# A change to a kernel

A Trainium2 kernel in Tile. Each change is traced through the code before it is run; then its result is given, and at the end why.

## The inputs

From the reference program:

~~~python
D_MODEL = 2048
BATCH = 1
SEQ = 256
DEPTH = 1
RET_H = 4
RET_DK = 256
RET_DV = 256
RET_W = RET_H * RET_DK
HG_H = 8
HG_DK = 128
HG_DV = 128
HG_W = HG_H * HG_DK
CHUNK = 128
IN_SIZES = [RET_W] * 4 + [HG_W] * 4 + [D_MODEL] * 2
IN_COLS = sum(IN_SIZES)
D_FF = 5632
CONV_W = 3
ROPE_BASE = 10000.0
NORM_EPS = 1e-6
HEAD_EPS = 1e-5
kernel_name = "hybrid_retention_hgrn2_convffn_adaln"
_drawn_inputs = setup_inputs
def setup_inputs(seed: int = 0) -> dict:
    key = jax.random.key(seed)
    ks = jax.random.split(key, 20)
    f32 = jnp.float32
    L = DEPTH
    nrm = lambda k, shape, scale: jax.random.normal(k, shape, f32) * scale
    x = nrm(ks[0], (BATCH, SEQ, D_MODEL), 1.0)
    c = nrm(ks[1], (BATCH, D_MODEL), 1.0)
    offset = jax.random.randint(ks[2], (BATCH, 1), 0, 1024, dtype=jnp.int32)
    positions = offset + jnp.arange(SEQ, dtype=jnp.int32)[None, :]
    return {
        "x": x,
        "c": c,
        "positions": positions,
        "w_ada": nrm(ks[3], (L, D_MODEL, 6 * D_MODEL), D_MODEL ** -0.5),
        "b_ada": nrm(ks[4], (L, 6 * D_MODEL), 0.01),
        "g_norm1": 1.0 + nrm(ks[5], (L, D_MODEL), 0.01),
        "w_in": nrm(ks[6], (L, D_MODEL, IN_COLS), D_MODEL ** -0.5),
        "w_ret_o": nrm(ks[7], (L, RET_H * RET_DV, D_MODEL), (RET_H * RET_DV) ** -0.5),
        "w_hg_o": nrm(ks[8], (L, HG_H * HG_DV, D_MODEL), (HG_H * HG_DV) ** -0.5),
        "w_out": nrm(ks[9], (L, D_MODEL, D_MODEL), D_MODEL ** -0.5),
        "hg_lb": nrm(ks[10], (L + 1, HG_W), 1.0),
        "g_norm2": 1.0 + nrm(ks[11], (L, D_MODEL), 0.01),
        "w_up": nrm(ks[12], (L, D_MODEL, 2 * D_FF), D_MODEL ** -0.5),
        "conv_w": nrm(ks[13], (L, CONV_W, 2 * D_FF), CONV_W ** -0.5),
        "conv_b": nrm(ks[14], (L, 2 * D_FF), 0.01),
        "w_down": nrm(ks[15], (L, D_FF, D_MODEL), D_FF ** -0.5),
        "g_final": 1.0 + nrm(ks[16], (D_MODEL,), 0.01),
    }
def setup_inputs(seed=0):
    import zlib
    import numpy as np
    out = dict(_drawn_inputs(seed))
    spreads = {}
    factors = {'b_ada': 3.334,
     'g_norm1': 8.0,
     'hg_lb': 3.11,
     'g_norm2': 8.0,
     'conv_b': 8.0,
     'g_final': 5.79}
    for name, (base, spread) in spreads.items():
        noise = np.random.default_rng([zlib.crc32(name.encode()), seed]).standard_normal(out[name].shape)
        drawn = base * np.exp(spread * noise) if base else spread * noise
        out[name] = __import__('jax').numpy.asarray(drawn.astype(out[name].dtype))
    for name, factor in factors.items():
        out[name] = (out[name] * factor).astype(out[name].dtype)
    return out
~~~

## The kernel

This version passes the check below. Parts that the changes do not touch are left out, as marked.

~~~python
import math
from collections import deque
from contextlib import ExitStack
from itertools import chain
import numpy as np
import concourse.bass as bass
import concourse.tile as tile
from concourse import mybir
from concourse._compat import with_exitstack
F32 = mybir.dt.float32
F32R = mybir.dt.float32r
BF16 = mybir.dt.bfloat16
I32 = mybir.dt.int32
AF = mybir.ActivationFunctionType
ALU = mybir.AluOpType
P = 128
D = 2048
T = 256
NT = T // P
KT = D // P
RH, RD = 4, 256
HH, HD = 8, 128
W1 = 1024
FF = 5632
FT = FF // P
G = 512
NORM_EPS = 1e-6
HEAD_EPS = 1e-5
FIRST = 4
RESIDENT = 2
ADA_EVERY = 11
LAG = 1
NOSYNC = mybir.DependencyInfo(mybir.DependencyClass.NoSync, mybir.DependencyReason.DATA)
SMALL = 70
C_RQ, C_RK, C_RV, C_RG, C_HQ, C_HF, C_HI, C_HG = (i * W1 for i in range(8))
C_GA, C_GB = 8 * W1, 8 * W1 + D
ATT = (C_HF, C_HF + G, C_HQ, C_HQ + G, C_HI, C_HI + G, C_RQ, C_RQ + G, C_RK, C_RK + G, C_RV, C_RV + G)
ROWS = (C_HI, C_HI + G, C_RV, C_RV + G)
GW = 2 * G
LEVELS = (64, 32, 16, 8, 4, 2, 1)
TWO_PI = 2.0 * math.pi
def _two_pi_parts():
    a = np.float32(6.28125)
    b = np.float32(round((TWO_PI - float(a)) * 2**18) / 2**18)
    c = np.float32(TWO_PI - float(a) - float(b))
    return float(a), float(b), float(c)
class Kernel:
    def __init__(self, ctx, tc, a):
        self.tc, self.nc, self.a = tc, tc.nc, a
        self.consts = ctx.enter_context(tc.tile_pool(name="consts", bufs=1))
        self.wp = ctx.enter_context(tc.tile_pool(name="wp", bufs=1))
        self.sb = ctx.enter_context(tc.tile_pool(name="sb", bufs=1))
        self.ps = ctx.enter_context(tc.tile_pool(name="ps", bufs=1, space=bass.MemoryType.PSUM))
        self.dram = ctx.enter_context(tc.tile_pool(name="dram", bufs=1, space=bass.MemoryType.DRAM))
        self.back = [deque(), deque()]
        self.rate = [0.0, 0.0]
        self.credit = [0.0, 0.0]
        self.n = 0
        self.ordered = True
    def blk(self, shape, dtype=F32, name="b"):
        self.n += 1
        return self.sb.tile(shape, dtype, name=f"{name}_{self.n}", tag="k4", bufs=27)
    def s2(self, shape, dtype=F32, name="m"):
        self.n += 1
        return self.sb.tile(shape, dtype, name=f"{name}_{self.n}", tag="k2", bufs=5)
    def s1(self, shape, dtype=F32, name="h"):
        self.n += 1
        return self.sb.tile(shape, dtype, name=f"{name}_{self.n}", tag="k1", bufs=7)
    def small(self, shape, dtype=F32, name="s", bufs=3):
        self.n += 1
        return self.sb.tile(shape, dtype, name=f"{name}_{self.n}", tag=name, bufs=bufs)
    def pg(self):
        self.n += 1
        t = self.ps.tile([P, 2, G], F32, name=f"pg_{self.n}", tag="pg", bufs=2)
        return [t[:, 0, :], t[:, 1, :], t]
    def po(self):
        self.n += 1
        return self.ps.tile([P, G], F32, name=f"po_{self.n}", tag="po", bufs=4)
    def po2(self):
        return [self.po(), self.po(), None]
    def parts(self, ps, rows):
        w = 1 if rows else 2
        if ps[2] is not None:
            z = ps[2]
            return [(slice(0, 2 * w), z if rows else z.rearrange("p u (j t) -> p (u j) t", j=2))]
        return [(slice(u * w, (u + 1) * w), ps[u].rearrange("p (j t) -> p j t", j=w)) for u in range(2)]
    def start(self, gen, q=0):
        self.back[q].append(gen)
        return gen
    def pace(self, q, us, steps):
        self.rate[q] = us / steps
        self.credit[q] = 0.0
    def turn(self, q):
        try:
            return next(self.back[q][0])
        except StopIteration:
            self.back[q].popleft()
            return 0.0
    def pump(self, part=1.0):
        for q in (1, 0):
            if not self.back[q]:
                self.credit[q] = 0.0
                continue
            self.credit[q] += self.rate[q] * part
            while self.back[q] and self.credit[q] > 0:
                us = self.turn(q)
                if us is None:
                    self.credit[q] = 0.0
                else:
                    self.credit[q] -= us
    def pin(self, ins):
        if self.ordered:
            self.tc.keep_in_program_order(ins)
        return ins
    def finish(self, *gens):
        for q in (1, 0):
            while any(g is b for b in self.back[q] for g in gens):
                self.turn(q)
    def load(self, src, m, w):
        self.n += 1
        raw = self.wp.tile([P, m, w], F32, name=f"raw_{self.n}", tag="raw", bufs=12)
        self.pin(self.nc.sync.dma_start(out=raw, in_=src))
        return raw
    def upper(self, src, m, w, gain=None):
        raw = self.load(src, m, w)
        if gain is not None:
            self.pin(self.nc.vector.tensor_tensor(raw, raw, gain[:, None, :].to_broadcast([P, m, w]), ALU.mult))
        self.n += 1
        wh = self.wp.tile([P, m, w], F32R, name=f"wh_{self.n}", tag="wh", bufs=4)
        wl = self.wp.tile([P, m, w], F32R, name=f"wl_{self.n}", tag="wl", bufs=4)
        self.pin(self.nc.scalar.activation(wh, raw, AF.Copy))
        return raw, wh, wl
    def rest(self, parts):
        raw, wh, wl = parts
        self.last = self.nc.vector.tensor_tensor(wl, raw, wh.bitcast(F32), ALU.subtract)
        self.pin(self.last)
        return wh, wl
    def pieces(self, src, kts, gain=None):
        uppers = []
        for k in range(0, kts, 2):
            m = min(2, kts - k)
            while len(uppers) <= k // 2 + (gain is not None) and 2 * len(uppers) < kts:
                at = 2 * len(uppers)
                z = min(2, kts - at)
                uppers.append(self.upper(src[:, at : at + z, :], z, G, gain))
            wh, wl = self.rest(uppers[k // 2])
            uppers[k // 2] = None
            yield [(k + j, wh[:, j, :], wl[:, j, :]) for j in range(m)]
    def mm_rows(self, ps, act, wh, wl, first, last, tiles=range(NT)):
        nc = self.nc
        for t in tiles:
            hi = act[:, t * P : (t + 1) * P]
            lo = act[:, T + t * P : T + (t + 1) * P]
            nc.tensor.matmul(ps[t], lhsT=hi, rhs=wh, start=first, stop=False)
            nc.tensor.matmul(ps[t], lhsT=hi, rhs=wl, start=False, stop=False)
            nc.tensor.matmul(ps[t], lhsT=lo, rhs=wh, start=False, stop=last)
    def mm_cols(self, ps, act, wh, wl, first, last):
        nc = self.nc
        hi, lo = act[:, :T], act[:, T:]
        for j in range(4):
            cs = slice(j * P, (j + 1) * P)
            opens = first and j % 2 == 0
            out = ps[j // 2][:, j % 2 * T : (j % 2 + 1) * T]
            nc.tensor.matmul(out, lhsT=wh[:, cs], rhs=hi, start=opens, stop=False, skip_group_check=True)
            nc.tensor.matmul(out, lhsT=wh[:, cs], rhs=lo, start=False, stop=False, skip_group_check=True)
            nc.tensor.matmul(out, lhsT=wl[:, cs], rhs=hi, start=False, stop=last, skip_group_check=True)
    def products(self, mm, ps, src, act, k0, kts, hold=0, first=True, last=True, gain=None):
        held = []
        for step in self.pieces(src[:, k0 : k0 + kts, :], kts, gain):
            for kt, wh, wl in step:
                if kt >= kts - hold:
                    held.append((kt, wh, wl))
                else:
                    mm(ps, act(k0 + kt), wh, wl, first and kt == 0, last and kt == kts - 1)
            self.pump(len(step) / 2)
        for t in range(NT if held else 0):
            for kt, wh, wl in held:
                mm(ps, act(k0 + kt), wh, wl, kt == 0, kt == kts - 1, [t])
        return ps
    def rows(self, src, act, k0=0, kts=KT, ps=None):
        return self.parts(self.products(self.mm_rows, ps or self.pg(), src, act, k0, kts), True)
    def put_split(self, dst, src):
        nc = self.nc
        nc.scalar.activation(dst[:, :, :T], src, AF.Copy)
        nc.vector.tensor_tensor(dst[:, :, T:], src, dst[:, :, :T].bitcast(F32), ALU.subtract)
    def constants(self):
        nc, a, c = self.nc, self.a, self.consts
        self.ones = c.tile([P, P], F32, name="ones")
        nc.vector.memset(self.ones, 1.0)
        self.eps1 = c.tile([P, 1], F32, name="eps1")
        nc.vector.memset(self.eps1, NORM_EPS)
        self.eps2 = c.tile([P, 1], F32, name="eps2")
        nc.vector.memset(self.eps2, HEAD_EPS)
        self.halfpi = c.tile([P, 1], F32, name="halfpi")
        nc.vector.memset(self.halfpi, math.pi / 2)
        self.silu = []
        self.sc = c.tile([P, D + 1], F32, name="sc")
        nc.vector.memset(self.sc[:, D:], 1.0)
        rows = [self.blk([1, GW], name="crow") for _ in range(2)]
        for u, row in enumerate(rows):
            nc.scalar.dma_start(out=row, in_=a["c"][:, u * GW : (u + 1) * GW])
        self.small_loads(nc.scalar, ("ident", "gn1"))
        for u in range(4):
            at = slice(u * G, (u + 1) * G)
            ps = self.po()
            nc.tensor.matmul(ps, lhsT=self.ones[0:1, :], rhs=rows[u // 2][:, u % 2 * G : (u % 2 + 1) * G], start=True, stop=True)
            self.silu.append((self.sc[:, at], ps))
    def small_loads(self, engine, names):
        for name in names:
            ap = self.a[name]
            t = self.consts.tile(list(ap.shape), ap.dtype, name=name)
            self.tc.keep_in_program_order(engine.dma_start(out=t, in_=ap))
            setattr(self, name, t)
    def rstd(self, ss, n, eps, cols, name="rs"):
        nc = self.nc
        r = self.small([P, cols], name=name)
        nc.scalar.activation(r, ss, AF.Sqrt, bias=eps, scale=1.0 / n)
        nc.vector.reciprocal(r, r)
        return r
    def load_x(self):
        out = [self.blk([P, 4, T], name="xT") for _ in range(4)]
        for i, z in enumerate(out):
            self.pin(self.nc.sync.dma_start(out=z, in_=self.a["xT"][:, 4 * i : 4 * i + 4, :]))
        return out
    def load_rows(self, j):
        z = self.blk([P, NT, G], name="xr")
        self.nc.sync.dma_start(out=z, in_=self.a["xR"][:, :, j * G : (j + 1) * G])
        return z
    def token_rstd(self, parts):
        nc = self.nc
        ps = self.po()[:, :NT]
        for i, z in enumerate(parts):
            for t in range(NT):
                nc.tensor.matmul(
                    ps[:, t : t + 1],
                    lhsT=z[:, t * P : (t + 1) * P],
                    rhs=self.ones[:, 0:1],
                    start=i == t == 0,
                    stop=i == len(parts) - 1,
                    skip_group_check=True,
                )
        q = self.small([P, NT], name="rq")
        nc.scalar.activation(q, ps, AF.Sqrt, bias=self.eps1, scale=1.0 / D)
        self.pin(nc.vector.reciprocal(q, q))
        ps = self.po()[:, :T]
        for t in range(NT):
            nc.tensor.matmul(ps[:, t * P : (t + 1) * P], lhsT=q[:, t : t + 1].to_broadcast([P, P]), rhs=self.ident, start=True, stop=True)
        return ps
    def sqrt_table(self):
        z = self.small([P, 1], name="warm")
        self.tc.keep_in_program_order(self.nc.scalar.activation(z, self.eps1, AF.Sqrt))
    def norm_x(self):
# ... lines 253 to 269 left out
        return parts
    def modulated(self, dst, x, k, sc, sh):
        act = self.nc.scalar.activation
        h = self.s1([P, T], name="h")
        self.pin(act(dst[:, :T], x, AF.Identity, bias=sh[:, k : k + 1], scale=sc[:, k : k + 1]))
        if k == 0:
            self.pin(self.nc.vector.tensor_scalar(h, x, sc[:, k : k + 1], sh[:, k : k + 1], ALU.mult, ALU.add))
        else:
            self.pin(act(h, x, AF.Identity, bias=sh[:, k : k + 1], scale=sc[:, k : k + 1]))
        self.pin(self.nc.vector.tensor_tensor(dst[:, T:], h, dst[:, :T].bitcast(F32), ALU.subtract))
    def turn_rows(self, ps, x, k, diag, t):
        for i in range(2):
            cols = slice((k + i) % 4 * P, ((k + i) % 4 + 1) * P)
            at = slice((NT * i + t) * P, (NT * i + t + 1) * P)
            self.pin(self.nc.tensor.matmul(ps[:, at], lhsT=x[k // 4][:, t, cols], rhs=diag[:, t, :], start=True, stop=True))
    def scaled(self, x, rs):
        z = self.s2([P, NT, 2 * P], name="xs")
        self.pin(self.nc.scalar.activation(z[:, 0, :], x[:, 0, :], AF.Copy, scale=rs[0]))
        self.pin(self.nc.vector.tensor_scalar(z[:, 1, :], x[:, 1, :], rs[1], None, ALU.mult))
        return z
    def turn_scaled(self, ps, z):
        for t in range(NT):
            for i in range(2):
                at = slice((NT * i + t) * P, (NT * i + t + 1) * P)
                self.pin(self.nc.tensor.transpose(ps[:, at], z[:, t, i * P : (i + 1) * P], self.ident))
    def modulated_half(self, ps, k, sc, sh, t):
        z = ps.rearrange("p (j t) -> p j t", j=2)
        h = self.s1([P, 2, P], name="hh")
        for i in range(2):
            j = k + i
            src = z[:, i, t * P : (t + 1) * P]
            if i == 1 and k + t == 0:
                self.pin(self.nc.vector.tensor_scalar(h[:, i, :], src, sc[:, j : j + 1], sh[:, j : j + 1], ALU.mult, ALU.add))
            else:
                self.pin(self.nc.scalar.activation(h[:, i, :], src, AF.Identity, bias=sh[:, j : j + 1], scale=sc[:, j : j + 1]))
        return h
    def split_half(self, dst, h, t, apart=False):
        nc = self.nc
        for i in (slice(0, 1), slice(1, 2)) if apart else (slice(0, 2),):
            hi, lo = [dst[:, i, u * T + t * P : u * T + (t + 1) * P] for u in range(2)]
            self.pin(nc.vector.tensor_copy(hi, h[:, i, :]))
            self.pin(nc.vector.tensor_tensor(lo, h[:, i, :], hi.bitcast(F32), ALU.subtract))
    def modulated2(self, dst, ps, k, sc, sh):
        nc = self.nc
        z = ps.rearrange("p (j t) -> p j t", j=2)
        hs = [self.s1([P, T], name="h") for _ in range(2)]
        for i, h in enumerate(hs):
            j = k + i
            self.pin(nc.scalar.activation(h, z[:, i, :], AF.Identity, bias=sh[:, j : j + 1], scale=sc[:, j : j + 1]))
        for i, h in enumerate(hs):
            self.pin(nc.vector.tensor_copy(dst[:, i, :T], h))
            self.pin(nc.vector.tensor_tensor(dst[:, i, T:], h, dst[:, i, :T].bitcast(F32), ALU.subtract))
    def times(self, k, n, r):
        x = self.xT[k // 4][:, k % 4 : k % 4 + n, :]
        ins = self.nc.vector.tensor_tensor(x, x, r[:, None, :].to_broadcast([P, n, T]), ALU.mult)
        self.pin(ins)
        return ins
    def ada_dot(self, src):
        nc = self.nc
        part = self.small([P, 2], name="dot", bufs=6)
        for u, w in enumerate((GW, D + 1 - GW)):
            raw = self.load(src[:, u * GW : u * GW + w], 1, w)
            dot = self.pin(nc.vector.scalar_tensor_tensor(raw[:, 0, :], raw[:, 0, :], 1.0, self.sc[:, u * GW : u * GW + w], ALU.mult, ALU.mult, accum_out=part[:, u : u + 1]))
            if not self.ordered:
                self.tc.add_manual_dep(dot.ins, self.last.ins.name, NOSYNC, reason="behind the weights traced ahead of it")
            yield 1.15
        return part
    def scale_shift(self, name, k, sc, sh, gn):
        act = self.nc.scalar.activation
        kk = slice(k, k + 1)
        part = yield from self.ada_dot(self.a[name][k, 0])
        self.pin(act(sc[:, kk], part[:, 0:1], AF.Identity, bias=part[:, 1:2]))
        self.pin(act(sc[:, kk], gn[:, kk], AF.Identity, bias=gn[:, kk], scale=sc[:, kk]))
        part = yield from self.ada_dot(self.a[name][k, 1])
        self.pin(act(sh[:, kk], part[:, 0:1], AF.Identity, bias=part[:, 1:2]))
    def gate_cols(self, name):
        gate = self.consts.tile([P, KT], F32, name=name)
        for k in range(KT):
            kk = slice(k, k + 1)
            part = yield from self.ada_dot(self.a[name][k])
            self.nc.scalar.activation(gate[:, kk], part[:, 0:1], AF.Identity, bias=part[:, 1:2])
        self.gate[name] = gate
    def gate_row(self, name):
        ps = self.po()[:KT, :P]
        self.nc.tensor.transpose(ps, self.gate[name], self.ident)
        piece = self.s1([KT, P], name="gr")
        self.nc.scalar.activation(piece, ps, AF.Copy)
        row = self.dram.tile([1, D], F32, name=f"{name}_row")
        self.nc.sync.dma_start(out=row.rearrange("o (k p) -> k (o p)", p=P), in_=piece)
        self.gate[name] = row
    def row(self, src, j, name):
        g = self.s2([P, G], name=name)
        self.nc.sync.dma_start(out=g, in_=src[:, j * G : (j + 1) * G].to_broadcast([P, G]))
        return g
    def ada2(self):
        for k in range(KT):
            yield from self.scale_shift("ada2", k, self.sc2, self.sh2, self.gn2)
    def trig(self):
        nc, c = self.nc, self.consts
        self.cos = c.tile([P, T], F32, name="cos")
        self.sin = c.tile([P, T], F32, name="sin")
# ... lines 371 to 376 left out
        magic = 12582912.0
        nc.vector.tensor_scalar(n, ang, 1.0 / TWO_PI, magic, ALU.mult, ALU.add)
        nc.vector.tensor_scalar(n, n, magic, None, ALU.subtract)
        yield 1.0
        for part in _two_pi_parts():
            nc.vector.scalar_tensor_tensor(ang, n, -part, ang, ALU.mult, ALU.add)
        nc.vector.tensor_scalar(ang, ang, 3.1415925, -3.1415925, ALU.min, ALU.max)
        nc.scalar.activation(n, ang, AF.Abs)
        nc.scalar.activation(self.sin, ang, AF.Sin)
        nc.scalar.activation(self.cos, n, AF.Sin, bias=self.halfpi, scale=-1.0)
        yield 1.3
    def lower_bound(self):
        nc, c = self.nc, self.consts
        self.lb = c.tile([P, HH], F32, name="lb")
        self.lb1 = c.tile([P, HH], F32, name="lb1")
# ... lines 392 to 396 left out
        nc.scalar.activation(e, e, AF.Exp)
        nc.vector.tensor_tensor(m, e[:, 0, :], e[:, 1, :], ALU.add)
        nc.vector.reciprocal(m, m)
        nc.vector.tensor_tensor(self.lb, e[:, 0, :], m, ALU.mult)
        nc.vector.tensor_scalar(self.lb1, self.lb, -1.0, 1.0, ALU.mult, ALU.add)
        yield 1.0
    def to_T(self, src, b):
        ps = self.po()
        for j in range(2):
            for t in range(NT):
                self.nc.tensor.transpose(ps[:, (2 * j + t) * P : (2 * j + t + 1) * P], src[:, t, (b + j) * P : (b + j + 1) * P], self.ident)
        return ps.rearrange("p (j t) -> p j t", j=2)
    def masked(self, at, lev, n, ps):
        shape = [P, 8, 4, 16 // n, n]
        dst = at.rearrange("p h (c z b u n) -> p (h c) z b u n", c=2, z=4, u=2, n=n)[:, :, :, :, 1, :]
        msk = self.lmask[:, lev, :].rearrange("p (z b n) -> p z b n", z=4, n=n)[:, None].to_broadcast(shape)
        src = ps.rearrange("p j (b n) -> p j b n", n=n)[:, :, None].to_broadcast(shape)
        self.nc.vector.copy_predicated(dst, msk, src)
    def hgrn(self, hb, hf, hq, v, gates):
        nc = self.nc
        f = self.blk([P, 4, T], name="f")
        k = self.blk([P, 4, T], name="k")
        b = self.blk([P, 4, T], name="b")
        nc.scalar.activation(f, hf, AF.Sigmoid)
        yield 3.0
        for h in range(4):
            g = slice(4 * hb + h, 4 * hb + h + 1)
            nc.scalar.activation(f[:, h, :], f[:, h, :], AF.Identity, bias=self.lb[:, g], scale=self.lb1[:, g])
            if h % 2:
                yield 1.0
        nc.scalar.activation(k, f, AF.Identity, bias=self.ones[:, 0:1], scale=-1.0)
        yield 1.0
        nc.vector.tensor_scalar(f, f, 2.0**-116, None, ALU.max)
        nc.scalar.activation(f, f, AF.Sqrt)
        yield 3.3
        nc.scalar.activation(f, f, AF.Ln)
        yield 3.3
        for h in range(4):
            for c in range(2):
                x = slice(c * P, (c + 1) * P)
                nc.vector.tensor_tensor_scan(b[:, h, x], self.ones, f[:, h, x], 0.0, ALU.mult, ALU.add)
            yield 0.7
        f = None
        q = self.blk([P, 4, T], name="q")
        nc.scalar.activation(q, hq, AF.Silu)
        yield 2.0
        at = self.blk([P, 4, T], name="at")
        nc.gpsimd.memset(at, 0.0)
        ke = self.s2([P, 4, P], name="ke")
        qe = self.s2([P, 4, P], name="qe")
        nc.scalar.activation(qe, b[:, :, P:], AF.Exp, scale=2.0)
        nc.vector.tensor_tensor(qe, qe, q[:, :, P:], ALU.mult)
        nc.vector.tensor_tensor(ke, b[:, :, P - 1 : P].to_broadcast([P, 4, P]), b[:, :, :P], ALU.subtract)
        nc.scalar.activation(ke, ke, AF.Exp, scale=2.0)
        nc.vector.tensor_tensor(ke, ke, k[:, :, :P], ALU.mult)
        yield 1.8
        ps = self.po()
        for h in range(4):
            nc.tensor.matmul(ps[:, h * P : (h + 1) * P], lhsT=ke[:, h, :], rhs=qe[:, h, :], start=True, stop=True)
        a01 = self.s2([P, 4, P], name="a01")
        nc.scalar.activation(a01, ps.rearrange("p (h t) -> p h t", h=4), AF.Copy)
        ps = self.po()
        for j in range(8):
            c, h = j // 4, j % 4
            for z in range(c * P, (c + 1) * P, 32):
                nc.tensor.matmul(ps[z % P : z % P + 32, j * 32 : (j + 1) * 32], lhsT=k[:, h, z : z + 32], rhs=q[:, h, z : z + 32], start=True, stop=True)
        for c in range(2):
            dst = at[:, :, c * P : (c + 1) * P].rearrange("p h (z x) -> p h z x", x=32)
            msk = self.ident.bitcast(I32).rearrange("p (z x) -> p z x", x=32)[:, None].to_broadcast([P, 4, 4, 32])
            src = ps[:, 4 * c * 32 : 4 * (c + 1) * 32].rearrange("p (h x) -> p h x", h=4)[:, :, None, :].to_broadcast([P, 4, 4, 32])
            nc.vector.copy_predicated(dst, msk, src)
            yield 0.7
        kt = self.blk([P, 4, T], name="kt")
        nc.gpsimd.memset(kt, 0.0)
        for lev, n in enumerate(LEVELS[:-2]):
            def halves(z):
                return z.rearrange("p h (b n) -> p (h b) n", n=2 * n)
            bb, qq, kk, kd = halves(b), halves(q), halves(k), halves(kt)
            e = halves(self.blk([P, 4, T], name="e"))
            nc.vector.tensor_tensor(e, bb, bb[:, :, n - 1 : n].to_broadcast([P, 2 * T // n, 2 * n]), ALU.subtract)
            eq = self.s2([P, 2 * T], name="eq")
# ... lines 478 to 485 left out
            for h in range(4):
                for c in range(2):
                    j = 2 * h + c
                    if n >= 32:
                        for z in range(0, P, 2 * n):
                            cols = slice(j * 64 + z // 2, j * 64 + z // 2 + n)
                            at_z = z + c * n
                            nc.tensor.matmul(ps[at_z : at_z + n, h * n : (h + 1) * n], lhsT=kt[:, h, c * P + z : c * P + z + n], rhs=eq[:, cols], start=True, stop=True)
                        continue
                    for z in range(0, P, 32):
                        q16 = slice(j * 64 + z // 2, j * 64 + z // 2 + 16)
                        nc.tensor.matmul(ps[z : z + 32, j * 16 : (j + 1) * 16], lhsT=kt[:, h, c * P + z : c * P + z + 32], rhs=eq[:, q16], start=True, stop=True)
            if n >= 32:
                for z in range(0, P, 2 * n):
                    for c in range(2):
                        dst = at[z : z + n, :, c * P + z + n : c * P + z + 2 * n]
                        src = ps[z + c * n : z + (c + 1) * n, : 4 * n]
                        nc.scalar.activation(dst, src.rearrange("p (h t) -> p h t", h=4), AF.Copy)
                yield 0.1
                continue
            self.masked(at, lev, n, ps[:, : 8 * 16].rearrange("p (j x) -> p j x", j=8))
            yield 0.7
        def fours(z):
            return z.rearrange("p h (c b n) -> p (h c) b n", c=2, n=4)
        bb, qq, kk, kd = fours(b), fours(q), fours(k), fours(kt)
        e = fours(self.blk([P, 4, T], name="e"))
        nc.vector.tensor_tensor(e, bb, bb[:, :, :, 1:2].to_broadcast([P, 8, 32, 4]), ALU.subtract)
        eq = self.blk([P, 8, P], name="eq2")
        eqv = eq.rearrange("p j (l b n) -> p j l b n", l=2, n=2)
        nc.scalar.activation(eqv[:, :, 0], e[:, :, :, 2:], AF.Exp, scale=2.0)
# ... lines 516 to 519 left out
        nc.scalar.activation(e3, e3, AF.Exp, scale=2.0)
        nc.scalar.activation(eqv[:, :, 1, :, 0], qq[:, :, :, 1], AF.Copy)
        nc.scalar.activation(kd[:, :, :, 2], kk[:, :, :, 2], AF.Copy)
        nc.vector.tensor_tensor(eqv[:, :, 0], eqv[:, :, 0], qq[:, :, :, 2:], ALU.mult)
        nc.vector.tensor_tensor(kd[:, :, :, :2], e[:, :, :, :2], kk[:, :, :, :2], ALU.mult)
        yield 1.5
        nc.vector.tensor_tensor(eqv[:, :, 1, :, 1], e3, qq[:, :, :, 3], ALU.mult)
        ps = self.po()
# ... lines 528 to 563 left out
    def rope(self, src):
        nc = self.nc
        tmp = self.blk([P, 4, T], name="rtmp")
        cos, sin = (z[:, None, :].to_broadcast([P, 4, T]) for z in (self.cos, self.sin))
        nc.vector.tensor_tensor(tmp, src, sin, ALU.mult)
        yield 1.1
        nc.vector.tensor_tensor(src, src, cos, ALU.mult)
        yield 1.1
        s, t = (z.rearrange("p (h u) t -> p h u t", u=2) for z in (src, tmp))
        nc.vector.tensor_tensor(s[:, :, 0, :], s[:, :, 0, :], t[:, :, 1, :], ALU.subtract)
        nc.vector.tensor_tensor(s[:, :, 1, :], s[:, :, 1, :], t[:, :, 0, :], ALU.add)
        yield 1.2
    def retention(self, hb, rq, rk, v, gates):
        nc = self.nc
        yield from self.rope(rq)
# ... lines 579 to 615 left out
    def gated(self, o, gate):
        if gate is not None:
            self.nc.vector.tensor_tensor(o, o, gate, ALU.mult)
            yield 1.1
        out = []
        for b in range(0, 4, 2):
            og = self.blk([P, 2, 2 * T], F32R, name="og")
            self.put_split(og, self.to_T(o, b))
            out.append(og)
            yield 0.8
        return out
    def run(self):
# ... lines 628 to 632 left out
        s1 = c.tile([P, KT], F32, name="s1")
        t1 = c.tile([P, KT], F32, name="t1")
        self.sc2 = c.tile([P, KT], F32, name="sc2")
        self.sh2 = c.tile([P, KT], F32, name="sh2")
        self.oh, self.orr = [None, None], [None, None]
        hT = [None] * 8
        def act(k):
            return hT[k // 2][:, k % 2, :]
        def ada1(k):
            if k > 0 and k % 2 == 0:
                ins = self.times(k, 2, rx_sb)
                self.tc.add_manual_dep(ins.ins, self.last.ins.name, NOSYNC, reason="behind the weights traced ahead of it")
            yield from self.scale_shift("ada1", k, s1, t1, self.gn1)
            if k % 2 == 0:
                hT[k // 2] = self.blk([P, 2, 2 * T], F32R, name="hT")
            self.modulated(act(k), self.xT[k // 4][:, k % 4, :], k, s1, t1)
            yield 0.7
        accs = [self.blk([P, NT, G] if c0 in ROWS else [P, 4, T], name="p") for c0 in ATT]
        done = [0] * len(ATT)
        mms = [self.mm_rows if c0 in ROWS else self.mm_cols for c0 in ATT]
        def take(g, ps, fresh):
            for at, z in self.parts(ps, ATT[g] in ROWS):
                dst = accs[g][:, at, :]
                if fresh:
                    nc.scalar.activation(dst, z, AF.Copy)
                else:
                    nc.vector.tensor_tensor(dst, dst, z, ALU.add)
        ada = [ada1(k) for k in range(KT)]
        for _ in range(3):
            next(ada[0])
        rx = self.token_rstd(parts)
        rx_sb = c.tile([P, T], F32, name="rx_sb")
        ps = [self.po2(), self.po2(), self.pg(), self.pg()][:FIRST]
        for k in range(2):
            for i in range(4 if k else 1):
                if k and i == 1:
                    self.times(k, 1, rx)
                next(ada[k])
# ... lines 671 to 674 left out
            rests = [self.rest(z) for z in uppers[:ahead]]
            for _ in ada[k]:
                pass
            for g in range(FIRST):
                if g >= ahead:
                    rests.append(self.rest(uppers[g] if g < len(uppers) else self.upper(a["wa"][g][:, k : k + 1, :], 1, G)))
                wh, wl = rests[g]
                if k == g == 0:
                    self.pin(nc.scalar.activation(rx_sb, rx, AF.Copy))
                mms[g](ps[g], act(k), wh[:, 0, :], wl[:, 0, :], k == 0, k == 1 and g >= RESIDENT)
        for _ in range(2):
            next(ada[2])
        self.ordered = False
        for gen in ada[2:]:
            self.start(gen, 1)
        for g in range(FIRST):
            done[g] = 2
            if g >= RESIDENT:
                take(g, ps[g], True)
        self.pace(1, 4, ADA_EVERY / 2)
        self.pace(0, 3.5, 24)
        work = 2 * FIRST
        g = FIRST
        att, gates = [], []
        small = False
        while min(done) < KT:
            if work > SMALL and not small:
                small = True
                self.small_loads(nc.sync, ("freq", "lbT", "lmask"))
                self.start(self.trig())
                self.start(self.lower_bound())
            have = min(KT, 2 + int((work - LAG) / ADA_EVERY))
            m = have - done[g]
            if m > 0:
                self.finish(*ada[:have])
                if g < RESIDENT:
                    self.products(mms[g], ps[g], a["wa"][g], act, done[g], m, first=False, last=have == KT)
                    if have == KT:
                        take(g, ps[g], True)
                else:
                    take(g, self.products(mms[g], self.pg(), a["wa"][g], act, done[g], m), done[g] == 0)
                done[g] = have
                work += m
                for hb in range(2):
                    for kind, first in ((self.hgrn, 0), (self.retention, 6)):
                        gs = [first + hb, first + 2 + hb, first + 4 + hb]
                        if g in gs and min(done[i] for i in gs) == KT:
                            self.pace(0, 14.0, 24)
                            att.append(self.start(kind(hb, *(accs[i] for i in gs), gates)))
            else:
                work += 0.5
            g = (g + 1) % len(ATT)
            if have == KT and done[0] < KT:
                g = min(i for i in range(len(ATT)) if done[i] < KT)
        self.xT = None
        del accs
        self.small_loads(nc.sync, ("gn2", "convw"))
        g1 = self.start(self.gate_cols("gate1"), 1)
        ada2 = self.start(self.ada2(), 1)
        self.pace(0, 143.0, 88)
        self.pace(1, 68.0, 96)
        sgb, sga = [], []
        for j in range(4):
            ps = self.rows(a["wb"][j], act)
            gt = self.blk([P, NT, G], name="gt")
            for at, z in ps:
                nc.scalar.activation(gt[:, at, :], z, AF.Silu)
            gates.append(gt)
        og = [[], []]
        def gating(i):
            for hb in range(2):
                og[i] += yield from self.gated((self.oh, self.orr)[i][hb], gates[2 + hb] if i else None)
        att.append(self.start(gating(0)))
        att.append(self.start(gating(1)))
        for j in range(8):
            gt = self.blk([P, NT, G], name="gt")
            for at, z in self.rows(a["wab"][j], act):
                nc.scalar.activation(gt[:, at, :], z, AF.Sigmoid)
            (sgb if j < 4 else sga).append(gt)
        hT = None
        self.finish(*att)
        self.pace(1, 44.0, 60)
        for j in range(4):
            for at, z in self.rows(a["whg"][j], lambda k: og[0][k // 2][:, k % 2, :], 0, 8):
                nc.vector.tensor_tensor(sgb[j][:, at, :], sgb[j][:, at, :], z, ALU.mult)
        og[0] = None
        mT = []
        def merged(m):
            yield 0.8
            for b in range(0, 4, 2):
                z = self.blk([P, 2, 2 * T], F32R, name="mT")
                self.put_split(z, self.to_T(m, b))
                mT.append(z)
                yield 0.8
        self.pace(0, 10.0, 16)
        merges = []
        for j in range(4):
            for at, z in self.rows(a["wret"][j], lambda k: og[1][k // 2][:, k % 2, :], 0, 8):
                nc.vector.tensor_tensor(sga[j][:, at, :], sga[j][:, at, :], z, ALU.mult)
            nc.vector.tensor_tensor(sga[j], sga[j], sgb[j], ALU.add)
            merges.append(self.start(merged(sga[j])))
        og = sga = sgb = None
        self.finish(g1)
# ... lines 778 to 781 left out
        def actm(k):
            if k // 2 >= len(mT):
                self.finish(*merges)
            return mT[k // 2][:, k % 2, :]
        ss = self.small([P, NT, 4], name="ss", bufs=2)
        for j in range(4):
            last = j == 3
            x1.append(self.load_rows(j))
            if not last:
                g = self.row(self.gate["gate1"], j, "g1")
            if j == 2:
                g3 = self.row(self.gate["gate1"], 3, "g1")
            elif last:
                g = g3
            ps = self.products(self.mm_rows, self.po2() if last else self.pg(), a["wout"][j], actm, 0, KT, hold=4 * last, gain=g if last else None)
            if last:
                g = None
                self.finish(ada2)
                up = self.pieces(a["wup"][0], KT)
                up = chain([next(up), next(up)], up)
                self.ordered = True
            if last:
                break
            for t in range(NT):
                self.residual(x1[j], ps, g, ss, j, t)
            if j == 2:
                part = self.row_part(ss)
        mT = None
        diag = self.s1([P, NT, P], name="diag")
        rs, turned, scaled = [], [], []
        h2T = [self.blk([P, 2, 2 * T], F32R, name="h2T") for _ in range(2)]
        begun = [next(up), next(up)]
        pu = self.pg()[:2] + self.pg()[:2]
        def half(j, t):
            return self.modulated_half(turned[j], 2 * j, self.sc2, self.sh2, t)
        def wide(j, t):
            for kt, wh, wl in begun[j]:
                self.up_wide(pu, h2T[j][:, kt % 2, :], wh, t, kt == t == 0)
        for t in range(NT):
            self.residual(x1[3], ps, g, None, 3, t)
            if t == 1:
# ... lines 823 to 843 left out
        def act2(k):
            while len(h2T) < KT // 2 and 2 * len(h2T) <= k + 4:
                j = len(h2T)
                while len(scaled) < min(j + 2 + (j == 2), KT // 2):
                    i = len(scaled)
                    scaled.append(None if i < len(turned) else self.scaled(x1[i // 2][:, :, i % 2 * 2 * P : (i % 2 + 1) * 2 * P], rs))
                if j >= len(turned):
                    turned.append(self.po())
                    self.turn_scaled(turned[j], scaled[j])
                h2T.append(self.blk([P, 2, 2 * T], F32R, name="h2T"))
                self.modulated2(h2T[j], turned[j], 2 * j, self.sc2, self.sh2)
            return h2T[k // 2][:, k % 2, :]
# ... lines 856 to 869 left out
    def residual(self, x, ps, g, ss, j, t):
        nc = self.nc
        z = ps[t]
        if g is not None:
            z = self.s2([P, G], name="gp")
            self.pin(nc.vector.tensor_tensor(z, ps[t], g, ALU.mult))
        self.pin(nc.vector.tensor_tensor(x[:, t, :], x[:, t, :], z, ALU.add))
        if ss is not None:
            self.square(x, ss, j, t)
    def square(self, x, ss, j, t):
        sq = self.s1([P, G], BF16, name="sq1")
        self.pin(self.nc.scalar.activation(sq, x[:, t, :], AF.Square, accum_out=ss[:, t, j : j + 1]))
    def row_part(self, ss):
        nc = self.nc
        part = self.small([P, NT], name="part", bufs=2)
        nc.vector.tensor_tensor(part, ss[:, :, 0], ss[:, :, 1], ALU.add)
        nc.vector.tensor_tensor(part, part, ss[:, :, 2], ALU.add)
        nc.vector.tensor_scalar(part, part, 1.0 / D, NORM_EPS, ALU.mult, ALU.add)
        return part
    def row_rstd(self, ss, part, t):
        r = self.small([P, 1], name="rr")
        self.pin(self.nc.scalar.activation(r, ss[:, t, 3:4], AF.Sqrt, bias=part[:, t : t + 1], scale=1.0 / D))
        self.pin(self.nc.vector.reciprocal(r, r))
        return r
    def up_wide(self, ps, act, wh, t, opens):
        rhs = act.rearrange("p (u t) -> p u t", u=2)[:, :, t * P : (t + 1) * P]
        for j in range(4):
            out = ps[j].rearrange("p (u t) -> p u t", u=2)[:, :, t * P : (t + 1) * P]
            self.pin(self.nc.tensor.matmul(out, lhsT=wh[:, j * P : (j + 1) * P], rhs=rhs, start=opens, stop=False, skip_group_check=True))
    def up_narrow(self, ps, act, wl):
        for j in range(4):
            self.pin(self.nc.tensor.matmul(ps[j][:, :T], lhsT=wl[:, j * P : (j + 1) * P], rhs=act[:, :T], start=False, stop=False, skip_group_check=True))
    def up_group(self, i, act2, gT, pieces, begun=None):
        nc = self.nc
        if begun:
# ... lines 905 to 909 left out
        for step in pieces:
# ... lines 911 to 937 left out
    def down(self, gT, x1, g2):
        nc, a = self.nc, self.a
        gs = []
        sqs = []
        def act(kt):
            if kt == 2 * len(gs):
                z = self.blk([P, 2, 2 * T], F32R, name="gs")
                self.put_split(z, gT[kt // 4][:, kt % 4 : kt % 4 + 2, :])
                gs.append(z)
            return gs[kt // 2][:, kt % 2, :]
        self.finish(g2)
        self.gate_row("gate2")
        self.sqrt_table()
        ss = self.small([P, NT, 4], name="ss", bufs=2)
        for j in range(4):
            last = j == 3
            if not last:
                g = self.row(self.gate["gate2"], j, "g2")
            if j == 2:
                g3 = self.row(self.gate["gate2"], 3, "g2")
            elif last:
                g = g3
            f = self.row(a["gf"], j, "gf")
            ps = self.products(self.mm_rows, (self.pg, self.po2)[j % 2](), a["wdown"][j], act, 0, FT, hold=8 * last, gain=g if last else None)
            if last:
                g = None
            if j == 0:
                gT = None
            if last:
                self.ordered = True
            for t in range(NT):
                self.residual(x1[j], ps, g, ss, j, t)
                if last:
                    y = self.s2([P, G], name="y")
                    self.pin(nc.vector.tensor_tensor(y, x1[j][:, t, :], f, ALU.mult))
# ... lines 973 to 977 left out
    def finished(self, x, r, t):
        nc = self.nc
        for j in (0, 1, 2, 3):
            z = x[j]
            if j == 1:
                self.pin(nc.scalar.activation(z, z, AF.Copy, scale=r))
            else:
                self.pin(nc.vector.tensor_scalar(z, z, r, None, ALU.mult))
            queue = nc.scalar if j % 2 else nc.sync
            self.pin(queue.dma_start(out=self.a["out"][:, t, j * G : (j + 1) * G], in_=z))
@with_exitstack
def layer_kernel(ctx: ExitStack, tc: tile.TileContext, aps):
    Kernel(ctx, tc, aps).run()
def _pack(w):
    k, n = w.shape
    return np.ascontiguousarray(w.reshape(k // P, P, n).transpose(1, 0, 2))
def _groups(w, starts):
    return np.stack([_pack(w[:, s : s + G]) for s in starts])
def _tables():
    t = np.arange(P)
    lmask = np.zeros((P, len(LEVELS), 64), np.int32)
    for i, n in enumerate(LEVELS):
        cols = t.reshape(-1, 2, n)[:, 1, :].reshape(-1)
# ... lines 1001 to 1003 left out
    tok = np.arange(T)
    diff = (tok[None, :] - tok[:, None]).astype(np.float64)
    full = np.where(diff >= 0, np.exp(np.maximum(diff, 0)[None] * log_g[:, None, None]), 0.0) * RD**-0.5
    decay = np.concatenate([full[:, :P, :], full[:, P:, P:]], axis=2).transpose(1, 0, 2)
    freq = np.float32(10000.0) ** (-np.arange(0, RD, 2, dtype=np.float32) / np.float32(RD))
    return {
        "lmask": lmask,
        "ident": np.eye(P, dtype=np.float32),
        "decay": np.ascontiguousarray(decay, dtype=np.float32),
        "freq": np.ascontiguousarray(freq.astype(np.float32).reshape(P, 1)),
    }
def _arrays(x, c, positions, w_ada, b_ada, g_norm1, w_in, w_ret_o, w_hg_o, w_out, hg_lb, g_norm2, w_up, conv_w, conv_b, w_down, g_final):
    cols = lambda v: np.ascontiguousarray(v.reshape(-1, P).T)
    wada, win, wup = w_ada[0], w_in[0], w_up[0]
    out = {
        "xT": _pack(np.ascontiguousarray(x[0].T)),
        "c": c.reshape(1, D),
        "pos": positions.reshape(1, T),
        "gn1": cols(g_norm1[0]),
        "gn2": cols(g_norm2[0]),
        "lbT": np.ascontiguousarray(hg_lb.reshape(2, HH, P).transpose(2, 0, 1)),
        "convw": np.ascontiguousarray(np.concatenate([conv_w[0], conv_b], axis=0).reshape(4, 2 * FT, P).transpose(2, 0, 1)),
        "gf": g_final.reshape(1, D),
        "xR": np.ascontiguousarray(x[0].reshape(NT, P, D).transpose(1, 0, 2)),
        "wb": _groups(win, [C_HG, C_HG + G, C_RG, C_RG + G]),
        "wab": _groups(win, [z + j * G for z in (C_GB, C_GA) for j in range(4)]),
        "whg": _groups(w_hg_o[0], [j * G for j in range(4)]),
        "wret": _groups(w_ret_o[0], [j * G for j in range(4)]),
        "wout": _groups(w_out[0], [j * G for j in range(4)]),
        "wdown": _groups(w_down[0], [j * G for j in range(4)]),
        "wup": np.stack([_pack(np.concatenate([wup[:, 2 * i * P : 2 * (i + 1) * P], wup[:, FF + 2 * i * P : FF + 2 * (i + 1) * P]], axis=1)) for i in range(FT // 2)]),
    }
    out["wa"] = _groups(win, ATT)
    adaT = np.concatenate([wada.T, b_ada[0][:, None]], axis=1).reshape(6, KT, P, D + 1)
    out["ada1"] = np.ascontiguousarray(adaT[[1, 0]].transpose(1, 0, 2, 3))
    out["ada2"] = np.ascontiguousarray(adaT[[4, 3]].transpose(1, 0, 2, 3))
    out["gate1"] = adaT[2]
    out["gate2"] = adaT[5]
    out.update(_tables())
    return out
def build(shapes):
    import concourse.bacc as bacc
    nc = bacc.Bacc("TRN2", target_bir_lowering=False, num_devices=1, dynamic_dma_scratch_size=1024)
    aps = {}
    for name, (shape, dtype) in shapes.items():
        aps[name] = nc.dram_tensor(f"in_{name}", shape, mybir.dt.from_np(np.dtype(dtype)), kind="ExternalInput").ap()
    aps["out"] = nc.dram_tensor("out_0", (P, NT, D), F32, kind="ExternalOutput").ap()
    with tile.TileContext(nc) as tc:
        layer_kernel(tc, aps)
    return nc
def kernel(**inputs):
    from concourse.bass_utils import run_bass_kernel_spmd
    arrays = _arrays(**{k: np.asarray(v) for k, v in inputs.items()})
    nc = build({k: (v.shape, v.dtype) for k, v in arrays.items()})
    r = run_bass_kernel_spmd(nc, [{f"in_{k}": v for k, v in arrays.items()}], core_ids=[0])
    return np.ascontiguousarray(np.asarray(r.results[0]["out_0"]).transpose(1, 0, 2)).reshape(1, T, D)
~~~

## The check

Each version is built for the chip and then run in the instruction-level simulator with its race detector on. The run must end, and the outputs must be finite and agree with the reference within bounds. A version can fail by a data race, a semaphore race, a deadlock, NaN or inf, wrong values, a read of memory that it has not written, or a refusal by the build. The simulator fills memory that was never written with NaN and refuses most reads of bytes that still belong to an earlier tile. Tile gives a tile its slot at its first write; tiles of one tag take their slots in the order in which the code first writes them, while other ready work may be reordered; a deadlock over slots is found when the kernel is built.

## Change 1, to the kernel above

~~~diff
--- before.py
+++ after.py
@@ -34,8 +34,10 @@
 SMALL = 70
 C_RQ, C_RK, C_RV, C_RG, C_HQ, C_HF, C_HI, C_HG = (i * W1 for i in range(8))
 C_GA, C_GB = 8 * W1, 8 * W1 + D
-ATT = (C_HF, C_HF + G, C_HQ, C_HQ + G, C_HI, C_HI + G, C_RQ, C_RQ + G, C_RK, C_RK + G, C_RV, C_RV + G)
-ROWS = (C_HI, C_HI + G, C_RV, C_RV + G)
+GATES = (C_HG, C_HG + G, C_RG, C_RG + G)
+ATT = (C_HF, C_HF + G, C_HQ, C_HQ + G, C_HI, C_HI + G, *GATES, C_RV, C_RV + G)
+ROWS = (C_HI, C_HI + G, *GATES, C_RV, C_RV + G)
+KEYS = (C_RQ, C_RK, C_RQ + G, C_RK + G)
 GW = 2 * G
 LEVELS = (64, 32, 16, 8, 4, 2, 1)
 TWO_PI = 2.0 * math.pi
@@ -164,6 +166,29 @@
             nc.tensor.matmul(out, lhsT=wh[:, cs], rhs=hi, start=opens, stop=False, skip_group_check=True)
             nc.tensor.matmul(out, lhsT=wh[:, cs], rhs=lo, start=False, stop=False, skip_group_check=True)
             nc.tensor.matmul(out, lhsT=wl[:, cs], rhs=hi, start=False, stop=last, skip_group_check=True)
+    def mm_wide(self, ps, act, wh, wl, first, last, pair):
+        nc = self.nc
+        cs = [slice(z * P, (z + 1) * P) for z in (pair, pair + 1)]
+        for z in range(2):
+            nc.tensor.matmul(ps[pair + z], lhsT=wh[:, cs[z]], rhs=act, start=first, stop=False)
+        for z in range(2):
+            nc.tensor.matmul(ps[pair + z][:, :T], lhsT=wl[:, cs[z]], rhs=act[:, :T], start=False, stop=last)
+    def wide_group(self, src, act):
+        nc = self.nc
+        pgs = [self.pg(), self.pg()]
+        ps = pgs[0][:2] + pgs[1][:2]
+        for step in self.pieces(src, KT):
+            for pair in (0, 2):
+                for kt, wh, wl in step:
+                    self.mm_wide(ps, act(kt), wh, wl, kt == 0, kt == KT - 1, pair)
+            self.pump(len(step) / 2)
+        out = self.blk([P, 4, T], name="p")
+        for pair in (0, 2):
+            dst = out[:, pair : pair + 2, :]
+            z = pgs[pair // 2][2]
+            nc.scalar.activation(dst, z[:, :, T:], AF.Copy)
+            nc.vector.tensor_tensor(dst, dst, z[:, :, :T], ALU.add)
+        return out
     def products(self, mm, ps, src, act, k0, kts, hold=0, first=True, last=True, gain=None):
         held = []
         for step in self.pieces(src[:, k0 : k0 + kts, :], kts, gain):
@@ -418,6 +443,7 @@
         k = self.blk([P, 4, T], name="k")
         b = self.blk([P, 4, T], name="b")
         nc.scalar.activation(f, hf, AF.Sigmoid)
+        hf = None
         yield 3.0
         for h in range(4):
             g = slice(4 * hb + h, 4 * hb + h + 1)
@@ -439,6 +465,7 @@
         f = None
         q = self.blk([P, 4, T], name="q")
         nc.scalar.activation(q, hq, AF.Silu)
+        hq = None
         yield 2.0
         at = self.blk([P, 4, T], name="at")
         nc.gpsimd.memset(at, 0.0)
@@ -696,6 +723,9 @@
         work = 2 * FIRST
         g = FIRST
         att, gates = [], []
+        def begin(kind, hb, *ins):
+            self.pace(0, 14.0, 24)
+            att.append(self.start(kind(hb, *ins, gates)))
         small = False
         while min(done) < KT:
             if work > SMALL and not small:
@@ -716,17 +746,22 @@
                 done[g] = have
                 work += m
                 for hb in range(2):
-                    for kind, first in ((self.hgrn, 0), (self.retention, 6)):
-                        gs = [first + hb, first + 2 + hb, first + 4 + hb]
-                        if g in gs and min(done[i] for i in gs) == KT:
-                            self.pace(0, 14.0, 24)
-                            att.append(self.start(kind(hb, *(accs[i] for i in gs), gates)))
+                    gs = [hb, 2 + hb, 4 + hb]
+                    if g in gs and min(done[i] for i in gs) == KT:
+                        begin(self.hgrn, hb, *(accs[i] for i in gs))
+                        for i in gs:
+                            accs[i] = None
             else:
                 work += 0.5
             g = (g + 1) % len(ATT)
             if have == KT and done[0] < KT:
                 g = min(i for i in range(len(ATT)) if done[i] < KT)
         self.xT = None
+        for gt in accs[6:10]:
+            nc.scalar.activation(gt, gt, AF.Silu)
+            gates.append(gt)
+        gt = None
+        v = accs[10:]
         del accs
         self.small_loads(nc.sync, ("gn2", "convw"))
         g1 = self.start(self.gate_cols("gate1"), 1)
@@ -734,12 +769,8 @@
         self.pace(0, 143.0, 88)
         self.pace(1, 68.0, 96)
         sgb, sga = [], []
-        for j in range(4):
-            ps = self.rows(a["wb"][j], act)
-            gt = self.blk([P, NT, G], name="gt")
-            for at, z in ps:
-                nc.scalar.activation(gt[:, at, :], z, AF.Silu)
-            gates.append(gt)
+        for hb in range(2):
+            begin(self.retention, hb, *[self.wide_group(a["wk"][2 * hb + i], act) for i in range(2)], v.pop(0))
         og = [[], []]
         def gating(i):
             for hb in range(2):
@@ -1025,7 +1056,7 @@
         "convw": np.ascontiguousarray(np.concatenate([conv_w[0], conv_b], axis=0).reshape(4, 2 * FT, P).transpose(2, 0, 1)),
         "gf": g_final.reshape(1, D),
         "xR": np.ascontiguousarray(x[0].reshape(NT, P, D).transpose(1, 0, 2)),
-        "wb": _groups(win, [C_HG, C_HG + G, C_RG, C_RG + G]),
+        "wk": _groups(win, KEYS),
         "wab": _groups(win, [z + j * G for z in (C_GB, C_GA) for j in range(4)]),
         "whg": _groups(w_hg_o[0], [j * G for j in range(4)]),
         "wret": _groups(w_ret_o[0], [j * G for j in range(4)]),
~~~

### Trace

1. The diff in order.
 - `ATT`, `ROWS`, `KEYS`: `ATT` keeps 12 entries. Indices 6 to 9 become the four gate groups (row layout), and 10 and 11 stay the retention values.
 - `mm_wide`/`wide_group`: takes both `pg` slots (four banks), the `wh`/`wl` tags, and one `k4` slot per call for the output.
 - `hgrn`: drops `hf` and `hq` after their last read.
 - `begin`: calls `self.pace(0, 14.0, 24)`, then starts a generator on queue 0.
 - Loop: only `hgrn` starts there, and its `accs` entries are cleared.
 - After the loop: in-place Silu on `accs[6:10]`; `v = accs[10:]`.
 - `wb` loop replaced by four `wide_group` calls and two `begin(self.retention, ...)`.
 - `_arrays`: `wb` becomes `wk`.

2. Indices. `FIRST` is 4 and touches indices 0 to 3 only (HF and HQ, column layout), which are unchanged. `hgrn` takes `[hb, 2 + hb, 4 + hb]`: HF, HQ, HI. `wk[2 * hb + i]` with `KEYS = (RQ, RK, RQ+G, RK+G)` gives rq, rk for each half. `gates` is filled in the order HG, HG+G, RG, RG+G, as `wb` gave it, so `gates[2 + hb]` is still the retention gate. No index is wrong.

3. Arithmetic of `mm_wide`. `act(kt)` is [128, 512]: hi in 0:256, lo in 256:512. The first matmul writes a full 2 KiB bank: wh·hi and wh·lo. The second adds wl·hi into columns 0:256. `start` is true at kt 0 only, one per bank, so no later start clears written bits; the Trainium skill's PSUM page says that a first matmul clears the bits over the bank it writes. The output is the upper half plus the lower half: wh·lo + wh·hi + wl·hi, the same three products as `mm_cols`. `pgs[pair // 2][2]` is [128, 2, 512], its slices match `dst` [128, 2, 256], and only one tensor operand of the add is in PSUM. Values are right.

4. Does the narrow matmul without `skip_group_check` upset the group check? It lands inside the columns that the same group opened, and no other group opens in that bank. Elsewhere the flag accompanies writes outside the opened columns or groups opened that way. Nothing printed settles the group check's rule; a small risk remains.

5. Gates used early? `hgrn` receives the list `gates` by reference, and the tail that may use it is left out. The list is filled right after the loop, before any `wide_group` pump, where `rows` formerly pumped before the first append. In the loop `hgrn` 0 has few steps to run, so the list is filled earlier than before.

6. Two `pg` slots at once: `take` and the previous `wide_group` read theirs before the next first write, and the readers lie on ScalarE and VectorE with no need of a later `pg`. They free, unless a reader's own output waits for a `k4` slot. That moves the question to `k4`.

7. Pace. `self.pace(0, 143.0, 88)` gives 1.625 us per step. It is set before the two `begin` calls, and each `begin` sets 14/24 = 0.583 and zeroes the credit. Trips: two wide groups are 16 steps, 26 us of background; the next two are 16 steps at 0.583, 9.3 us; the eight `wab` groups are 64 steps, 37 us. That is about 73 us after the loop, where the old schedule gave 96 steps at 1.625. Does the slow rate leave attention unfinished while `sgb` and `sga` fill?

8. Cost of `hgrn` from printed yields: 3.0 + 2.0 + 1.0 + 3.3 + 3.3 + 2.8 + 2.0 + 1.8 + 1.4 = 20.6 before the level loop; the levels, the last stage and left-out yields add perhaps 15 to 20. In the loop's end `hgrn` 0 gets a few microseconds, so it ends near the second pair of wide groups, and `hgrn` 1 runs through `wab`. Both retentions wait behind it on queue 0, since `turn` takes only `self.back[q][0]`.

9. Count `k4` (27 slots) during `wab`, about four groups in (18.7 us of background).
 - hT: 8, all read by every later `wab` group.
 - keys `p`: 4, read only by the queued retentions.
 - `v`: 2.
 - retention gates 2 and probably `gates[1]`: 3.
 - `self.oh[0]`: 1, read by `gating(0)`, queued later.
 - hi of `hgrn` 1: 1.
 - k, b, q, at: 4.
 - `gt` of j = 0 to 3: 4.
 Total 27. Next come `kt`, `e` and, later, `eq2`, while `gt` 4 to 7 also want slots: about 34 at the worst.

10. Could one free in time? hT frees only after the matmuls of j = 7. Those need `pg` slots, which are freed by Sigmoid writes into later `gt` tiles, and first writes of a tag keep code order. The keys and `v` free only when the retentions run, whose blocks come after. `hgrn` 1's temporaries free only with its own further blocks. `sgb` tiles are read after `whg`. So a blocked `kt` or `gt` waits on tiles whose last readers stand behind it: a cycle.

11. Does the old order fit by the same count? At 1.625 per step, `hgrn` 1 was well into its levels as `wab` began: hT 8, gates 3, retention inputs 6, oh 1, hi 1, temporaries 7, and one `gt` make 27. It fits at the edge, which supports the count. The shift of step 7 lets four or more extra `gt` tiles coincide with the same temporaries. `hf` and `hq` are already counted as free.

12. Even if the left-out part of `hgrn` is cheaper than estimated, retention is unfinished at j = 7: 8 + 8 plus keys, values, gates and outputs come to about 24 before its temporaries. The exact moment rests on left-out yields. Data races are closed by Tile's tracking, and `wk` is loaded under its name. The expected first failure is a slot cycle found at build, ranked above the open group-check point of step 4.

Verdict before the run: it deadlocks (chance of passing: 27 in 100).

### Result

The version deadlocked.

~~~text
DeadlockException: Deadlock detected!
Tile kt_700_4833 (needed by I-4834, InstMemset from kernel.py::497) is waiting for a slot of tag 'k4' of pool 'sb' (bufs=27); all of that tag's slots are held by at_676_4660, b_583_4035, gt_575_4008, gt_604_4184, gt_629_4354, gt_655_4529, hT_127_691, hT_176_1017, hT_222_1331, hT_267_1658, hT_308_1926, hT_351_2260, hT_45_186, hT_80_413, k_582_4034, oh_551_3841, p_21_134, p_23_136, p_24_137, p_25_138, p_26_139, p_27_140, p_470_3145, p_511_3514, p_539_3760, p_574_4003, q_666_4595.
Tile pg_749_5177 (needed by I-5184, InstMatmult from kernel.py::156) is waiting for a slot of tag 'pg' of pool 'ps' (bufs=2); all of that tag's slots are held by pg_685_4710, pg_720_4946.
Tile wh_764_5268 (needed by I-5270, InstActivation from kernel.py::133) is waiting for a slot of tag 'wh' of pool 'wp' (bufs=4); all of that tag's slots are held by wh_751_5180, wh_755_5203, wh_759_5227, wh_762_5250.
Tile raw_793_5497 (needed by I-5498, InstDMACopy from kernel.py::124) is waiting for a slot of tag 'raw' of pool 'wp' (bufs=12); all of that tag's slots are held by raw_763_5266, raw_766_5286, raw_768_5323, raw_772_5346, raw_774_5364, raw_775_5367, raw_778_5388, raw_781_5396, raw_783_5414, raw_785_5432, raw_787_5469, raw_790_5489.
If the tiles on a line above must be live at the same time, raise bufs= for their tag or give some of them another tag.
  line 1088, in kernel: nc = build({k: (v.shape, v.dtype) for k, v in arrays.items()})
  line 1082, in build: with tile.TileContext(nc) as tc:
~~~

## Trying a fix

Steps 7, 9 and 10 found it: `kt_700` is the 28th `k4` tile beside `gt_575`, `gt_604`, `gt_629`, `gt_655`, eight `hT` and ten `p`. `begin` replaces 143/88 by 14/24 after the loop. A repair must keep the faster rate there, so that `hgrn` leads the `gt` writes.

~~~diff
--- before.py
+++ after.py
@@ -725,5 +725,4 @@
         att, gates = [], []
         def begin(kind, hb, *ins):
-            self.pace(0, 14.0, 24)
             att.append(self.start(kind(hb, *ins, gates)))
         small = False
@@ -749,4 +748,5 @@
                     gs = [hb, 2 + hb, 4 + hb]
                     if g in gs and min(done[i] for i in gs) == KT:
+                        self.pace(0, 14.0, 24)
                         begin(self.hgrn, hb, *(accs[i] for i in gs))
                         for i in gs:
@@ -767,5 +767,5 @@
         g1 = self.start(self.gate_cols("gate1"), 1)
         ada2 = self.start(self.ada2(), 1)
-        self.pace(0, 143.0, 88)
+        self.pace(0, 143.0, 80)
         self.pace(1, 68.0, 96)
         sgb, sga = [], []
~~~

Thirty-two wide steps now pay about 57 us instead of 35, so `hgrn` 1 should be about as far at the first `wab` group as in the passing kernel. 143/80 instead of 143/88 covers the two credit resets lost in the loop. More background per step only removes `gt` tiles from beside its temporaries. The margin in left-out tails is unknown, and step 4's group check is still untested; these are the main risks. Chance of passing: 72 in 100.

The patched version passed the check.

The run confirms that the build finds no slot cycle and that the simulator's check passes; the patched version was not run on a chip. The patch cures the fault and adds no wait. It keeps the whole change and gives up only the slower queue 0 rate after the loop. The hunk 143/80 was not tested alone, so the need for it is not proven. How near the patched order comes to the 27 slots rests on left-out yields; the order fits at these rates, and no edge in the code makes it fit at others. "A repair must keep the faster rate there" is too strong: retiming the Sigmoid groups would be another place to mend.

## Why change 1 failed

The deciding rule comes from the stated check: a tile gets its slot at its first write, and the tiles of one tag are first written in code order. A tile whose last reader stands behind a blocked first write therefore cannot free until that write gets a slot, and when all of that tag's slots are held by such tiles, none of them ever frees. Before the change every attention generator was started inside the loop, so the 14/24 rate was always set before `self.pace(0, 143.0, 88)`, which then held for the `wb`, `wab` and `whg` groups.

On a chip. The build stops while the instructions are being ordered, so no program exists and nothing reaches a chip.

The trace in hindsight. Step 7 decided the case, and steps 9 and 10 completed it with the count and the cycle. The recounts hold: 20.6 us in step 8, 26 + 9.3 + 37 in step 7, 27 in step 9. Step 11 overstates in one place: the old `wb` loop gave 32 steps at 1.625, or 52 us. With the few microseconds of the loop and step 8's 36 to 41 us for the first `hgrn`, the second was likely only near the end of its 20.6 us before the levels as `wab` began, not well into them. Steps 8, 11 and 12 rested partly on left-out yields and guessed lifetimes; the seven temporaries of step 11 are shown by no run. Its count of 27 for the old order does not prove that the old order sits at the edge. The doubt of step 4 about `mm_wide` without `skip_group_check` is settled for the build and simulator, since the patched version keeps it and passed.

To carry over. When a change moves the start of background generators past a later pacing call, check whether the start helper resets the rate, then count the slots of the shared tag at the rate that results, with the tiles held by generators still queued.
